# A change to a kernel

A Trainium2 kernel in raw Bass. Each change is traced through the code before it is run; then its result is given, and at the end why.

## The inputs

From the reference program:

~~~python
D_MODEL = 2048
BATCH = 1
SEQ = 256
DEPTH = 1
MIX_WIDTH = D_MODEL
DIFF_WIDTH = MIX_WIDTH // 2
MLA_WIDTH = MIX_WIDTH - DIFF_WIDTH
DIFF_HEAD_DIM = 64
DIFF_V_DIM = 2 * DIFF_HEAD_DIM
DIFF_HEADS = DIFF_WIDTH // DIFF_V_DIM
DIFF_ROT_DIM = DIFF_HEAD_DIM // 4
ROPE_THETA = 500000.0
LAMBDA_INIT_STD = 0.1
MLA_V_DIM = 128
MLA_HEADS = MLA_WIDTH // MLA_V_DIM
MLA_NOPE_DIM = 128
MLA_ROPE_DIM = 64
MLA_ROPE_THETA = 10000.0
Q_LORA_RANK = D_MODEL // 4
KV_LORA_RANK = D_MODEL // 8
D_FF = 4 * D_MODEL
Q_BLOCK = 128
NORM_EPS = 1e-6
N_MOD = 6
DIFF_Q_COLS = DIFF_HEADS * 2 * DIFF_HEAD_DIM
DIFF_K_COLS = DIFF_HEADS * 2 * DIFF_HEAD_DIM
DIFF_V_COLS = DIFF_HEADS * DIFF_V_DIM
IN_COLS = DIFF_Q_COLS + DIFF_K_COLS + DIFF_V_COLS + Q_LORA_RANK + KV_LORA_RANK + MLA_ROPE_DIM
HEAD_DIM = 128
MOBA_HEADS = 8
MOBA_BLOCK = 256
MOBA_TOPK = 3
DSA_HEADS = 8
IDX_HEADS = 16
IDX_DIM = 64
DSA_TOPK_MAX = 256
D_FF_2 = 4 * D_MODEL
ROPE_THETA_2 = 10000.0
Q_CHUNK = 32
RMS_EPS = 1e-6
def setup_inputs(seed=0):
    out = dict(first_inputs(seed))
    for name, value in second_inputs(seed + 1).items():
        if name != "x":
            out[name + "_2"] = value
    return out
def setup_inputs(seed=0):
    import zlib
    import numpy as np
    out = dict(_drawn_inputs(seed))
    spreads = {}
    factors = {'g_norm_mix': 5.476,
     'lambda_q1': 3.966,
     'lambda_k1': 5.527,
     'lambda_q2': 8.0,
     'lambda_k2': 8.0,
     'g_diff_sub': 4.765,
     'g_q_a': 8.0,
     'g_kv_a': 6.742,
     'g_norm_ffn': 2.827,
     'g_pre_mix_2': 2.905,
     'g_post_mix_2': 16.339,
     'g_pre_ffn_2': 49.662,
     'g_post_ffn_2': 89.151}
    for name, (base, spread) in spreads.items():
        noise = np.random.default_rng([zlib.crc32(name.encode()), seed]).standard_normal(out[name].shape)
        drawn = base * np.exp(spread * noise) if base else spread * noise
        out[name] = __import__('jax').numpy.asarray(drawn.astype(out[name].dtype))
    for name, factor in factors.items():
        out[name] = (out[name] * factor).astype(out[name].dtype)
    return out
~~~

## The kernel

This version passes the check below. Parts that the changes do not touch are left out, as marked.

~~~python
from contextlib import ExitStack
import numpy as np
import concourse.bass as bass
from concourse import mybir
ALU = mybir.AluOpType
ACT = mybir.ActivationFunctionType
AX = mybir.AxisListType
F32 = mybir.dt.float32
F32R = mybir.dt.float32r
I32 = mybir.dt.int32
P = 128
D = 2048
S = 256
# ... lines 14 to 31 left out
NC = 512
CHUNK = CK * NC
# ... lines 34 to 51 left out
def constants():
# ... lines 53 to 74 left out
    parts = [("ident", np.eye(P)), ("ones", np.ones((P, P))), ("turn64", turn(64, 32)),
# ... lines 76 to 83 left out
    return np.ascontiguousarray(np.concatenate([m for _, m in parts], 1).astype(np.float32)), at
# ... lines 85 to 97 left out
def build(nc, A, out, at):
# ... lines 99 to 108 left out
    with ctx:
# ... lines 110 to 121 left out
        consts = sb("consts_sb", [P, at["inv_d"][1]])
# ... lines 123 to 137 left out
        ps = ctx.enter_context(nc.psum_tensor("ps", [P, 8, 512], F32))
        def const(name):
            a, b = at[name]
            return consts[:, a:b]
        ident, ones = const("ident"), const("ones")
# ... lines 143 to 150 left out
        mod_rows = work[:, 2, NC:2 * NC]
# ... lines 152 to 182 left out
        ada_used, acc_cleared, seg_reduced, mod_ready = (sem(n) for n in ("ada_used", "acc_cleared", "seg_reduced", "mod_ready"))
# ... lines 184 to 258 left out
        norm_at = {name: i for i, (name, _) in enumerate(NORMS)}
        block = ctx.enter_context(nc.Block())
        @block.sync
        def _(sp):
            def load(dst, src):
                sp.dma_start(dst, src).then_inc(consts_landed, 16)
            load(consts[:, :], A["consts"])
# ... lines 266 to 313 left out
            def slot(n, width=NC):
                return raw[n % RAW][:, 0:CK * width].rearrange("p (t n) -> p t n", n=width)
            def groups(n0, d, w, col, per, t0=0):
                for u in range(2):
                    for c in range(per):
                        n = n0 + u * per + c
                        chunk(n, d, (slot(n), w[:, bass.ds(t0 + CK * c, CK), bass.ds(col + u * NC, NC)]))
            def loop(phase, w, col, pairs, per=FULL):
                n0 = first[phase][0]
                with sp.Fori(0, pairs) as i:
                    groups(n0, i * (2 * per), w, i * (2 * NC) + col, per)
            w = tiled["w_in"]
            for pair in range(2):
                groups(2 * FULL * pair, 0, w, 2 * pair * NC, FULL)
            groups(first["v1"][0], 0, w, 4 * NC, FULL)
            for c in range(FULL):
                n = first["qlat"][0] + c
                chunk(n, 0, (slot(n), w[:, CK * c:CK * c + CK, 6 * NC:7 * NC]))
            for c in range(FULL):
                n = first["kvlat"][0] + c
                rows = w[:, CK * c:CK * c + CK, 7 * NC:7 * NC + 320]
# ... lines 335 to 343 left out
            for c in range(4):
                n = first["kvb"][0] + c
                chunk(n, 0, (slot(n), tiled["w_kv_b"][:, :, c * NC:(c + 1) * NC]))
            for p, (g, q, c) in enumerate(OUT1):
                n = first["out1"][0] + p
                chunk(n, 0, (slot(n), tiled["w_out"][:, CK * c:CK * c + CK, q * NC:(q + 1) * NC]))
                if 2 <= p < 2 * KT - 4:
                    scale_half(p + 4)
            def feed_forward(phase, w1, w2):
                n0 = first[phase][0]
                with sp.Fori(0, QUARTERS) as q:
                    with sp.Fori(0, 2) as i:
                        groups(n0, q * (8 * FULL) + i * (2 * FULL), w1, q * D + i * (2 * NC), FULL)
                    with sp.Fori(0, 2) as i:
                        groups(n0 + 4 * FULL, q * (8 * FULL) + i * (2 * FULL), w2, i * (2 * NC), FULL, q * KT)
# ... lines 359 to 361 left out
            groups(first["v2a"][0], 0, w, 4 * NC, FULL)
            groups(first["qi2"][0], 0, w, 12 * NC, FULL)
            for c in range(FULL):
                n = first["ki2"][0] + c
                rows = w[:, CK * c:CK * c + CK, 14 * NC:14 * NC + 80]
                chunk(n, 0, (slot(n, 144)[:, :, IDX_DIM:144], rows), (slot(n, 144)[:, :, 0:IDX_DIM], rows[:, :, 0:IDX_DIM]))
            loop("qk2b", w, 6 * NC, 2)
            groups(first["v2b"][0], 0, w, 10 * NC, FULL)
            loop("gates", w, 14 * NC + 80, 4)
# ... lines 371 to 374 left out
            for q in range(4):
                sp.wait_ge(y_copied, QT * (q + 1))
                sp.dma_start(out[0][:, q * NC:(q + 1) * NC].rearrange("(t p) n -> p t n", p=P), out_tok[:, :, q * NC:(q + 1) * NC])\
# ... lines 378 to 381 left out
        def _(pool):
# ... lines 383 to 437 left out
        def _(act):
# ... lines 439 to 481 left out
            def warm_root():
                nc.scalar.activation(work[:, 6, 1000:1002], ones[:, 0:2], ACT.Sqrt)
# ... lines 484 to 534 left out
            act.wait_ge(mod_ready, 2)
# ... lines 536 to 644 left out
            act.wait_ge(mod_ready, 5)
# ... lines 646 to 664 left out
            act.wait_ge(mod_ready, 8)
# ... lines 666 to 698 left out
            act.wait_ge(mod_ready, 11)
# ... lines 700 to 707 left out
        def _(dve):
# ... lines 709 to 732 left out
            def finish_row(seg):
                dve.wait_ge(seg_reduced, seg + 1)
                b = VEC["b_ada"] + seg * KT
                V.tensor_tensor(mods[:, seg * KT:(seg + 1) * KT].rearrange("p (j c) -> p j c", c=4),
                                ps[:, 7, :].rearrange("p (c j n) -> p n j c", c=4, j=4)[:, 0],
                                vecs[:, b:b + KT].rearrange("p (j c) -> p j c", c=4), ALU.add).then_inc(mod_ready, 1)
            def finish(seg):
                dve.wait_ge(seg_reduced, seg + 1)
                b = VEC["b_ada"] + seg * KT
                V.tensor_tensor(mods[:, seg * KT:(seg + 1) * KT], ps[:, 5 + seg % 3, 0:KT], vecs[:, b:b + KT], ALU.add).then_inc(mod_ready, 1)
# ... lines 743 to 809 left out
            def root(name, bank=4):
                dve.wait_ge(sum_spread, norm_at[name] + 1)
                inverse_root(ps[:, bank, 0:S], 1.0 / (norm_tiles[name] * P), rstd, rstd2, root_tmp)
# ... lines 813 to 862 left out
            def rope(x, cos, sin, bank=4):
                k, n = ropes[0], x.shape[1]
                ropes[0] += 1
                rot = ps[:, bank:bank + (n + 1) // 2, :].rearrange("p b (j n) -> p (b j) n", n=S)[:, 0:n, :]
# ... lines 867 to 914 left out
            dve.wait_ge(mod_ready, 2)
# ... lines 916 to 952 left out
            group(n0, g0, out=values(vtok(DV)[:, :, 0:NC]), after=diff_step(0, {1: rope_keys(0), 3: rope_keys(1)}))
            group(n0 + FULL, g0 + 1, out=values(vtok(DV)[:, :, NC:2 * NC]), after=diff_step(1, {3: lambda: finish_row(2)}))
# ... lines 955 to 1082 left out
            def third_sum():
                add_squares("ffn", 2)
                dve.wait_ge(mod_ready, 5)
# ... lines 1086 to 1101 left out
            dve.wait_ge(mod_ready, 5)
# ... lines 1103 to 1131 left out
            dve.wait_ge(mod_ready, 8)
# ... lines 1133 to 1174 left out
            def rotated_groups(phase, phase_v, q0, v0, m0, start=None, batches=lambda g: {}, after={}):
# ... lines 1176 to 1180 left out
                for u in range(2):
                    group(n0 + FULL * u, g0 + u, out=values(vtok(v0)[:, :, u * NC:(u + 1) * NC]), batches=batches(4 + u),
# ... lines 1183 to 1240 left out
            def post(name, bank, k):
# ... lines 1242 to 1245 left out
                for q in range(4):
                    tile = slice(4 * q, 4 * q + 4)
                    link(V.tensor_tensor(y[:, tile, :], y[:, tile, :], spread(ps[:, bank, 0:S], 4), ALU.mult))
# ... lines 1249 to 1256 left out
            dve.wait_ge(mod_ready, 11)
# ... lines 1258 to 1271 left out
            def last_segment():
                finish(11)
                dve.wait_ge(mod_ready, 12)
# ... lines 1275 to 1281 left out
        def _(pe):
            M = nc.tensor.matmul
# ... lines 1284 to 1286 left out
            def product(h, l, right, out, start, stop):
                M(out, h, right[:, 0:S], start=start, stop=False)
                M(out, h, right[:, S:2 * S], start=False, stop=False)
                return M(out, l, right[:, 0:S], start=False, stop=stop)
            def group(n, g, per=FULL, d=0, dg=0, src=acts, tile0=0, width=NC, places=(0, 1, 2, 3), fresh=None, middle=None, batches={},
# ... lines 1292 to 1318 left out
            def value_product(out, k, hw, lw, start, stop):
                for t in range(QT):
                    xh, xl = acts[:, k, t * P:(t + 1) * P], acts[:, k, S + t * P:S + (t + 1) * P]
                    M(out(t), xh, hw, start=start, stop=False)
                    M(out(t), xh, lw, start=False, stop=False)
                    last = M(out(t), xl, hw, start=False, stop=stop)
                return last
            def value_group(n, g, middle=None, batches={}, pairs=False, after={}):
                free(g)
                for c in range(FULL):
                    slot = (n + c) % SPLIT
                    pe.wait_ge(lo_ready, n + c + 1)
                    h = hi[slot][:, :].rearrange("p (t n) -> p t n", n=NC)
                    l = lo[slot][:, :].rearrange("p (t n) -> p t n", n=NC)
# ... lines 1333 to 1350 left out
            def turn(matrix, x, g, bank=4):
# ... lines 1352 to 1356 left out
                for b in range(0, n, 2):
                    m = min(2, n - b)
                    last = M(ps[:, bank + b // 2, 0:m * S], const(matrix), x[:, b:b + m, :], start=True, stop=True)
                last.then_inc(turned, 1)
            def reduce_segment(seg, acc):
                pe.wait_ge(ada_used, ADA * KT * (seg + 1))
                if seg >= 3:
                    pe.wait_ge(mod_ready, seg - 2)
                for t in range(KT):
                    last = M(ps[:, 5 + seg % 3, t:t + 1], ada_acc(acc)[:, t * P:(t + 1) * P], ones[:, 0:1], start=True, stop=True)
                last.then_inc(seg_reduced, 1)
            def spread_sum(name, bank=4):
# ... lines 1369 to 1374 left out
                for j in range(tiles):
                    last = M(ps[:, bank, 0:S], ones, sq_sum[:, j, :], start=j == 0, stop=j == tiles - 1)
# ... lines 1377 to 1379 left out
            for k, rows in enumerate(VEC_ROWS):
                m = sum(r for _, r in rows)
# ... lines 1382 to 1385 left out
            M(ps[:, 1, 0:S], ones[0:1, :], pos_f, start=True, stop=True).then_inc(pos_spread, 1)
            pe.wait_ge(lam_row, 1)
            M(ps[:, 2, 0:1], ones[0:1, :], lam_work[0:1, 133:134], start=True, stop=True).then_inc(lam_spread, 1)
# ... lines 1389 to 1399 left out
            for s in range(2):
                for k in range(KT):
                    n = KT * s + k
                    pe.wait_ge(start_landed[n % START], 16 * (n // START + 1))
                    for j in range(4):
                        last = M(ps[32 * j:32 * j + 32, 5 + s, :], silu_wide[:, k, :], start_ring[n % START][:, j * NC:(j + 1) * NC],
# ... lines 1406 to 1409 left out
            def turn_rows(seg):
                pe.wait_ge(rows_copied, seg + 1)
                if seg:
                    pe.wait_ge(mod_ready, seg)
# ... lines 1414 to 1416 left out
            def pair(p):
# ... lines 1418 to 1421 left out
                for j in range(4):
                    last = M(ps[32 * j:32 * j + 32, 6, :], silu_wide[:, k, :],
                             pair_tiles[p % 2][j // 2][:, (j % 2) * NC:(j % 2 + 1) * NC], start=k == 0, stop=k == KT - 1)
# ... lines 1425 to 1430 left out
            def diff_scores(i, t):
# ... lines 1432 to 1437 left out
                for j in range(4):
                    r, tile = slice(DIFF_DH * (j % 2), DIFF_DH * (j % 2 + 1)), 2 * i + j // 2
                    last = M(ps[:, 4 + j % 2, (j // 2) * S:(j // 2 + 1) * S], proj[r, DQ + tile, t * P:(t + 1) * P], proj[r, DK + tile, :],
# ... lines 1441 to 1448 left out
            def diff_values(i):
                pe.wait_ge(pT_ready, 2 * i + 2)
                pe.wait_ge(group_out, first["v1"][1] + 1 + i // 2)
                for j in range(2):
                    for kt in range(QT):
                        last = M(ps[:, 7, j * S:(j + 1) * S], vtok(DV)[:, kt, (2 * i + j) * P:(2 * i + j + 1) * P], diff_pT[:, kt, j, :],
# ... lines 1455 to 1484 left out
            value_group(n0 + FULL, g0 + 1, pairs=True, after=diff_step(1, {2: rows_2}, (mod_ready, 3)))
# ... lines 1486 to 1493 left out
            def head_sums():
                for h in range(2):
                    pe.wait_ge(dn_sq, h + 1)
                    for c in range(HEADS * QT // 2):
                        at = h * HEADS * QT // 2 + c
                        last = M(ps[:, 4, at:at + 1], work[:, h, c * P:(c + 1) * P], ones[:, 0:1], start=True, stop=True)
# ... lines 1500 to 1503 left out
            def head_spread():
                pe.wait_ge(mod_ready, 4)
                pe.wait_ge(roped, 6)
                for h in range(2):
                    pe.wait_ge(dn_diagonal, h + 1)
                    for b in range(2):
                        last = M(ps[:, 4 + 2 * h + b, :], ones, work[:, 2 + h, b * 512:(b + 1) * 512], start=True, stop=True)
# ... lines 1511 to 1518 left out
            for c in range(4):
# ... lines 1520 to 1528 left out
                for q in range(QT):
                    o = out[:, 2 + q, :].rearrange("p (h n) -> p h n", n=P)
                    for t in range(2):
                        xh, xl = acts[:, 12 + t, q * P:(q + 1) * P], acts[:, 12 + t, S + q * P:S + (q + 1) * P]
                        M(o, xh, h[:, t, :, 1, :], start=t == 0, stop=False)
                        M(o, xh, l[:, t, :, 1, :], start=False, stop=False)
                        last = M(o, xl, h[:, t, :, 1, :], start=False, stop=t == 1)
# ... lines 1536 to 1540 left out
            def mla_scores(i, t):
                b = mla_banks(i, t)
                for j in range(4):
                    o = b[:, j % 2, (j // 2) * S:(j // 2 + 1) * S]
                    r = slice(MLA_ROPE * (j % 2), MLA_ROPE * (j % 2 + 1))
                    M(o, proj[:, QN + 4 * i + j, t * P:(t + 1) * P], proj[:, KN + 4 * i + j, :], start=True, stop=False)
                    last = M(o, proj[r, QR + 2 * i + j // 2, t * P:(t + 1) * P], proj[r, KPE, :], start=False, stop=True)
# ... lines 1548 to 1555 left out
            def mla_values(i):
                pe.wait_ge(pT_ready, MLA0 + 2 * i + 2)
                o = mla_out(i)
                for j in range(4):
                    for kt in range(QT):
                        last = M(o[:, j, :], vtok(VM)[:, kt, (4 * i + j) * P:(4 * i + j + 1) * P], pT[:, kt, j, :],
                                 start=kt == 0, stop=kt == QT - 1)
                last.then_inc(pv_done, 1)
            def second_scores():
                mla_values(0)
                pe.wait_ge(group_out, first["out1"][1])
                mla_scores(1, 0)
            def second_tokens():
                pe.wait_ge(o_split, 2)
                mla_scores(1, 1)
            pe.wait_ge(roped, 7)
            pe.wait_ge(group_out, first["kvb"][1] + 2)
            pe.wait_ge(dn_normed, 2)
            mla_scores(0, 0)
            mla_scores(0, 1)
            hooks = {28: lambda: reduce_segment(4, 0), 3: lambda: mla_turn(0, 0), 4: lambda: mla_turn(0, 1), 6: second_scores, 9: second_tokens, 10: lambda: mla_turn(1, 0),
                     12: lambda: mla_turn(1, 1), 13: lambda: mla_values(1)}
            n0, g0 = first["out1"]
            split_ready = {0: 1, 16: 2, 18: 3}
            for p, (g, q, c) in enumerate(OUT1):
                if p == out1_first[g]:
                    free(g0 + g)
                if p in split_ready:
                    pe.wait_ge(o_split, split_ready[p])
                pe.wait_ge(lo_ready, n0 + p + 1)
                slot = (n0 + p) % SPLIT
                h = hi[slot][:, :].rearrange("p (t n) -> p t n", n=NC)
                l = lo[slot][:, :].rearrange("p (t n) -> p t n", n=NC)
                out = out_banks(g0 + g)
                for t in range(CK):
                    k = CK * c + t
                    for j in range(4):
                        js = slice(j * P, (j + 1) * P)
                        last = product(h[:, t, js], l[:, t, js], acts[:, k, :], out[:, j, :], p == out1_first[g] and t == 0 and j % 2 == 0,
                                       p == out1_last[g] and t == CK - 1 and j % 2 == 1)
                last.then_inc(weights_used, 1)
                if p in hooks:
                    hooks[p]()
            def step_scores(i, t):
                if i == 0:
                    pe.wait_ge(x_updated, 4)
                    pe.wait_ge(shift_roped, 8 + 2 + 1)
                    pe.wait_ge(ix_relu, BATCHES)
                    if t:
                        pe.wait_ge(mod_ready, 10)
                elif t:
                    pe.wait_ge(o_stored, 4 + i)
                b = step_banks(i, t)
                for j in range(4):
                    last = M(b[:, j % 2, (j // 2) * S:(j // 2 + 1) * S], proj[:, QUERY[i] + j, t * P:(t + 1) * P], proj[:, KEYS[i] + j, :],
                             start=True, stop=True)
                last.then_inc(scored, 1)
            def step_turn(i, t):
                pe.wait_ge(probs_ready, 2 * (STEP0 + i) + t + 1)
                b = step_banks(i, t)
                for kt in range(QT):
                    for j in range(4):
                        last = nc.tensor.transpose(b[:, kt, j * P:(j + 1) * P], scores[t][:, PLACE[j], kt * P:(kt + 1) * P], ident)
                last.then_inc(p_turned, 1)
            def step_values(i):
                pe.wait_ge(pT_ready, 2 * (STEP0 + i) + 2)
                pe.wait_ge(group_out, first["gates"][1])
                o, v = step_out(i), vtok((MV, SV)[i // 2])
                for j in range(4):
                    for kt in range(QT):
                        h = 4 * (i % 2) + j
                        last = M(o[:, j, :], v[:, kt, h * P:(h + 1) * P], pT[:, kt, j, :], start=kt == 0, stop=kt == QT - 1)
                last.then_inc(pv_done, 1)
            def step_hooks(i):
                def at_0():
                    if i == 0:
                        reduce_segment(9, 1)
                    step_scores(i, 0)
                return [{0: at_0, 2: lambda: step_scores(i, 1), 7: lambda: step_turn(i, 0)},
                        {0: lambda: step_turn(i, 1), 3: lambda: step_values(i)}]
            def stats(buf, begin, end, width=1, tile0=0):
                for j in range(4):
                    for t in range(QT):
                        right = ones[:, 0:1] if width == 1 else pair_cols[:, tile0 + j, :]
# ... lines 1640 to 1645 stand in the diff
                pe.wait_ge(sq_ready, piece0[name] + 4)
                stats(sq_piece[1], False, True).then_inc(stat_ready, 1)
            def piece_stats(name, q, width=1):
                pe.wait_ge(sq_ready, piece0[name] + q + 1)
                stats(stat_piece[q], q == 0, q == 3, width, 4 * q).then_inc(stat_read, 1)
            spreads = [0]
            def spread_root(out):
# ... lines 1653 to 1660 stand in the diff
                        group(n0 + FULL * u, g0 + u, FULL, dq * (8 * FULL) + i * (2 * FULL), dq * 8 + i * 2, fresh=fresh if u == 0 else None)
                with pe.Fori(0, 2) as i:
                    for u in range(2):
                        group(n0 + (4 + u) * FULL, g0 + 4 + u, FULL, dq * (8 * FULL) + i * (2 * FULL), dq * 8 + i * 2, src=f_acts,
                              fresh={KT - 4: (group_out, dq * 8 + (g0 + 4))} if u == 0 else None)
            def feed_forward(phase, name, after):
                n0, g0 = first[phase]
                with pe.Fori(0, QUARTERS - 1) as q:
                    quarter(n0, g0, q, normed_pieces(name))
                if phase == "ff1":
                    for seg in (5, 6, 7):
                        reduce_segment(seg, seg - 5)
                e = QUARTERS - 1
                n0, g0 = n0 + 8 * FULL * e, g0 + 8 * e
                with pe.Fori(0, 2) as i:
                    for u in range(2):
                        group(n0 + FULL * u, g0 + u, FULL, i * (2 * FULL), i * 2)
# ... lines 1678 to 1686 stand in the diff
                    pe.wait_ge(wi_copied, 1)
                else:
                    pe.wait_ge(ix_relu, b)
                for j in range(4):
                    h = h0 + j
                    r = slice(IDX_DIM * (h % 2), IDX_DIM * (h % 2 + 1))
                    last = M(ps[:, 6 + j % 2, (j // 2) * S:(j // 2 + 1) * S], proj[r, QI + h // 2, t * P:(t + 1) * P], tables[r, 3, :],
                             start=True, stop=True)
                last.then_inc(ix_scored, 1)
            def rotated_groups(phase, phase_v, q0, fresh=None, start=None, batches=lambda g: {}, after={}):
                n0, g0 = first[phase]
                for g in range(4):
                    group(n0 + FULL * g, g0 + g, fresh=fresh if g == 0 else None, batches=batches(g), after=after if g == 0 else {},
                          middle=None if g else start)
                n1, g1 = first[phase_v]
                for u in range(2):
                    value_group(n1 + FULL * u, g1 + u, batches=batches(4 + u))
            rotated_groups("qk2a", "v2a", MQ, normed_pieces("premix"), after={2: lambda: reduce_segment(8, 0)})
            n0, g0 = first["qi2"]
            for u in range(2):
                group(n0 + FULL * u, g0 + u)
            n0, g0 = first["ki2"]
            group(n0, g0, width=P + IDX_HEADS, places=(0, 2))
            def start_index():
                pe.wait_ge(group_out, first["ki2"][1] + 1)
                for t in range(QT):
                    last = nc.tensor.transpose(ps[:, 6, t * IDX_HEADS:(t + 1) * IDX_HEADS], tables[0:IDX_HEADS, 2, t * P:(t + 1) * P],
                                               ident[0:IDX_HEADS, 0:IDX_HEADS])
                last.then_inc(wi_turned, 1)
            rotated_groups("qk2b", "v2b", SQ, None, start_index, index_batches)
            n0, g0 = first["gates"]
            for g in range(2 * STEPS):
                group(n0 + g * FULL, g0 + g, after=step_hooks(g // 2)[g % 2])
# ... lines 1720 to 1734 stand in the diff
                    for j in range(4):
                        last = nc.tensor.transpose(ps[:, 4 * t + q, j * P:(j + 1) * P], xT[:, 4 * q + j, t * P:(t + 1) * P], ident)
                    last.then_inc(y_turned, 1)
_INS = ["x", "c", "positions", "w_ada", "b_ada", "g_norm_mix", "w_in", "lambda_q1", "lambda_k1", "lambda_q2", "lambda_k2",
        "g_diff_sub", "g_q_a", "w_q_b", "g_kv_a", "w_kv_b", "w_out", "g_norm_ffn", "w_ff1", "w_ff2", "g_final", "c_2",
        "w_ada_2", "b_ada_2", "g_pre_mix_2", "g_post_mix_2", "w_in_2", "w_moba_out_2", "w_dsa_out_2", "w_o_2",
        "g_pre_ffn_2", "g_post_ffn_2", "w_ff1_2", "w_ff2_2"]
def kernel(**inputs):
    import concourse.bacc as bacc
    from concourse.bass_utils import run_bass_kernel_spmd
    nc = bacc.Bacc("TRN2", target_bir_lowering=False, num_devices=1)
    arrays, aps = {}, {}
    table, at = constants()
    given = {name: np.ascontiguousarray(inputs[name]) for name in _INS}
    given["consts"] = table
    for name, a in given.items():
        arrays[f"in_{name}"] = a
        aps[name] = nc.dram_tensor(f"in_{name}", a.shape, mybir.dt.from_np(a.dtype), kind="ExternalInput").ap()
    out = nc.dram_tensor("out", (1, S, D), F32, kind="ExternalOutput").ap()
    build(nc, aps, out, at)
    r = run_bass_kernel_spmd(nc, [arrays], core_ids=[0])
    return r.results[0]["out"]
~~~

## The check

Each version is built for the chip and then run in the instruction-level simulator with its race detector on. The run must end, and the outputs must be finite and agree with the reference within bounds. A version can fail by a data race, a semaphore race, a deadlock, NaN or inf, wrong values, a read of memory that it has not written, or a refusal by the build. The simulator fills memory that was never written with NaN and refuses most reads of bytes that still belong to an earlier tile. The race detector takes semaphore waits and drains, with what follows from them, as order. Queue order serves between TensorE's matmuls and transposes, except in the row-tile case below; on another engine it does not order a compute instruction's write after an earlier compute instruction's read, whatever the distance. It also counts as data races, when nothing orders them, two engines on one PSUM bank and 32-partition quadrant, reads included; two matmuls from different row tiles of one tiling mode into one bank and quadrant; and two Pool instructions in which different Q7 cores both read or both write the same 16 partitions, the cores being counted from each operand's start partition. A wait on an engine's compute instruction covers its earlier compute instructions. Most reads of SBUF or PSUM bytes last written under another tensor's name are refused, padding included.

## Change 1, to the kernel above

~~~diff
--- before.py
+++ after.py
@@ -1640,6 +1640,9 @@
                         last = M(ps[:, 4, t * width:(t + 1) * width], buf[:, j, t * P:(t + 1) * P], right,
                                  start=begin and j == 0 and t == 0, stop=end and j == 3 and t == QT - 1)
                 return last
+            def stay_warm(bank, n):
+                for _ in range(n):
+                    M(ps[:, bank, :], ones, consts[:, 0:NC], start=True, stop=True)
             def added_stats(name):
                 pe.wait_ge(sq_added, adds0[name] + 2)
                 stats(sq_sum, True, False)
@@ -1653,8 +1656,12 @@
                 spreads[0] += 1
                 pe.wait_ge(rs_diagonal, spreads[0])
                 M(out, ones, diagonal.rearrange("p t n -> p (t n)"), start=True, stop=True).then_inc(rs_spread, 1)
+            pe.wait_ge(mod_ready, 5)
+            stay_warm(6, 2)
             added_stats("ffn")
+            stay_warm(6, 1)
             spread_root(ps[:, 5, 0:S])
+            stay_warm(6, 3)
             def quarter(n0, g0, dq, fresh=None, last=False):
                 with pe.Fori(0, 2) as i:
                     for u in range(2):
@@ -1678,9 +1685,13 @@
                 for q in range(4):
                     group(n0 + (4 + q) * FULL, g0 + 4 + q, src=f_acts, fresh={KT - 4: (group_out, g0 + 4)} if q == 0 else None, after=after(q))
             feed_forward("ff1", "ffn", lambda q: {4: lambda: piece_stats("final", q - 1, 2)} if q else {})
+            pe.wait_ge(mod_ready, 8)
+            stay_warm(6, 4)
             piece_stats("final", 3, 2)
+            stay_warm(6, 3)
             spread_root(ps[:, 5, 0:S])
             spread_root(ps[:, 4, 0:S])
+            stay_warm(6, 1)
             def index_batch(b):
                 t, h0 = b // 4, 4 * (b % 4)
                 if b == 0:
@@ -1720,15 +1731,26 @@
             loop("moba", 2, HALF, fresh={0: (o_split, 4), 4: (o_split, 5)})
             loop("dsa", 2, HALF, 8, fresh={0: (o_split, 6), 4: (o_split, 7)})
             loop("o2", 2, fresh={4 * q: (o_split, 8 + q) for q in range(4)})
+            pe.wait_ge(mod_ready, 10)
+            stay_warm(7, 4)
             added_stats("post")
+            stay_warm(7, 1)
             spread_root(ps[:, 5, 0:S])
             reduce_segment(10, 2)
             for q in range(4):
                 piece_stats("preffn", q)
+                if q < 3:
+                    stay_warm(7, 1)
+            stay_warm(7, 1)
             spread_root(ps[:, 5, S:2 * S])
+            stay_warm(7, 3)
             feed_forward("ff2", "preffn", lambda q: {} if q else {3: lambda: reduce_segment(11, 0)})
+            pe.wait_ge(mod_ready, 12)
+            stay_warm(6, 2)
             added_stats("postffn")
+            stay_warm(6, 1)
             spread_root(ps[:, 7, 0:S])
+            stay_warm(6, 2)
             for q in range(4):
                 pe.wait_ge(x_updated, 8 + q + 1)
                 for t in range(QT):
~~~

### Trace

1. The diff, hunk by hunk.
- Hunk 1 adds `stay_warm(bank, n)`: n matmuls with stationary `ones`, moving `consts[:, 0:NC]`, output `ps[:, bank, :]` and start=True, stop=True. It has no increment.
- Hunk 2, before ff1: PE wait on `mod_ready` 5, then bank 6 matmuls, 2 + 1 + 3, around `added_stats("ffn")` and the spread into bank 5.
- Hunk 3, after ff1: wait on `mod_ready` 8, then bank 6, 4 + 3 + 1.
- Hunk 4, after o2: wait on `mod_ready` 10, then bank 7: 4, 1, one after each of pieces 0 to 2, 1, 3. After ff2: wait on `mod_ready` 12, then bank 6: 2, 1, 2.

2. Operands. `ones` is [128, 128] F32. `consts[:, 0:512]` is [128, 512] F32, and the output is [128, 512] F32, exactly one 2 KiB bank. `head_spread` issues the same form, `M(ps[:, 4 + 2 * h + b, :], ones, work[...512 columns])`. TensorE reads SBUF and writes PSUM, so memories and sizes are legal.
Is `consts` at least 512 wide? The printed parts start with ident, ones and turn64, 128 columns each if turn64 is a full matrix, which makes 384. More parts follow up to `inv_d`, on lines left out. `S`-wide data is not in question here, and nothing printed makes the table narrower than 512. The bytes come from `load(consts[:, :], A["consts"])`, the whole tensor under its own name. PE has been using `ident` and `ones` from that load since the start of its program. One DMA fills all columns, so the first read of any of them is already ordered.

3. Do the new start=True matmuls clear somebody's accumulation? The Trainium skill's PSUM page says that the first matmul's flag clears the bits of the whole 2 KiB bank on the quadrants written, and only that bank. `stats` accumulates in `ps[:, 4, ...]`, with start only at `begin and j == 0 and t == 0`. For preffn the group stays open over q = 0..3, and `stay_warm(7, 1)` falls between its pieces. Bank 7 is not bank 4, so the bits of bank 4 stay. The same holds for "final", open while bank 6 is written.

4. Do weight groups use banks 5 to 7? In ff1 `reduce_segment` for 5, 6, 7 writes `ps[:, 5 + seg % 3, ...]`, banks 7, 5, 6, between quarters, with no wait on a group's evacuation. `piece_stats` writes bank 4 inside group hooks. In a passing kernel those writes cannot meet group outputs, so groups hold banks 0 to 3. No group result lies in 6 or 7.

5. Hunk 2: who last touched bank 6? Hook 28 of out1 runs `reduce_segment(4, 0)`: 5 + 4 % 3 = 6. The reader is `finish(4)`, `ps[:, 5 + seg % 3, 0:KT]`, which increments `mod_ready`. Each segment adds one, so segment 4 brings it to 5. PE waits for exactly 5, hence the DVE read has completed. Earlier users (MLA scores, turns, outputs) had to be clear of bank 6 before p = 28; PE waits `o_split` 3 at p = 18. The new wait is the one thing that orders the new write after `finish(4)`, and its number is right.
Can the wait hang? DVE's `third_sum` itself has `dve.wait_ge(mod_ready, 5)`, and another such wait follows. `finish(4)` therefore precedes the third sum's use of the modulation. It needs only `seg_reduced` 5, issued by PE at p = 28. Where the root for ffn stands is left out, but the hook with the squares comes first. Nothing printed makes `finish(4)` depend on `added_stats`.

6. After it, DVE reads banks 4 and 5 for the statistics and the spread, while PE writes bank 6: different banks. During ff1, `reduce_segment(7, 2)` writes bank 6 after the warm matmuls. Both are TensorE, and the PSUM page states that PSUM writes land in issue order. All the warm matmuls use the full array rows, so no row tiles arise among them.

7. Hunk 3. Segments 5, 6, 7 are read by `finish` from banks 7, 5, 6; the last makes `mod_ready` 8. The PE wait of 8 covers the bank 6 read and the earlier ones. Their `seg_reduced` increments were issued before the last quarter, so the DVE side can progress without anything after the new wait; DVE's own wait on 8 stands before the second layer's work. The exact line of `finish(7)` is left out.
Next, `spread_root` writes banks 5 and 4, and the last warm matmul writes 6. Then `reduce_segment(8, 0)` writes 5 + 8 % 3 = 7. Bank 6 is next used by `start_index` and `index_batch`, both on PE, and their readers wait `wi_turned` or `ix_scored`. The 16-row transpose follows many groups later and is in the same queue as the warm writes; a full-height matmul is not a row tile of its tiling mode.

8. Hunk 4, bank 7 before "post". Users since segment 8: `finish(8)`, index scores on 6 + j % 2, and the steps' scores, turns and outputs. `step_scores(0, 0)` waits `ix_relu` for all batches; (0, 1) waits `mod_ready` 10, because segment 9 sits in bank 5. So the new wait for 10 is already met.
Is the last step's output possibly still being read? `step_out(3)` holds the second half of the DSA values. The dsa loop waits `(o_split, 6)` and `(o_split, 7)`, and its matmuls consume the split of that output, so the PSUM read precedes them by data. The o2 loop waits further, up to `o_split` 11. The step's turned probabilities in PSUM were copied before `pT_ready`, which `step_values(3)` waited for. The warm write comes after all of these.

9. Should bank 7 be 6 here? `reduce_segment(10, 2)` writes 5 + 10 % 3 = 6, and DVE reads it in `finish(10)` at some time during the following pieces. The added matmuls there all name bank 7, so they miss that read. The spread for preffn goes to bank 5, columns S to 2S, and post reads its spread from `ps[:, bank, 0:S]`; bank 7 is not involved. In ff2 `reduce_segment(11, 0)` writes bank 7 after the warm matmuls, on the same engine.

10. After ff2. Bank 6 was last read by `finish(10)` (11), bank 7 by `finish(11)` (12). Waiting for 12 covers both. Does 12 come without PE's later work? `last_segment` runs `finish(11)`, which needs only `seg_reduced` 12, issued in the last quarter's q = 0 group. Its call line is left out. It is a separate function, in the manner of the hooks that run within groups. A hang would need DVE to enter the postffn root first. The old code writes bank 7 in `spread_root(ps[:, 7, 0:S])` with no `mod_ready` wait, so `finish(11)` lies before `rs_diagonal` in any case; a gap remains only between the statistics and that point.

11. Tail. `stay_warm(6, 2)` precedes the transposes into `ps[:, 4 * t + q, ...]`. Bank 6 is t = 1, q = 2, on the same engine, start-to-finish order. The copies wait on `y_turned`. DVE reads bank 7 while PE writes bank 6. The values are overwritten and never read.

12. Weighing. No output depends on a warm result, every bank chosen is idle, and the semaphore thresholds match the segments. The riskiest access is the first warm write to bank 6 after `reduce_segment(4, 0)`; `pe.wait_ge(mod_ready, 5)` closes it. The remaining doubt is the unseen placement of `last_segment` and `finish(7)` against the new waits. The forecast is a pass.

Verdict before the run: it passes the check (chance of passing: 90 in 100).

### Result

The version passed the check. It also gave the right result on a Trainium2 chip.

## Why change 1 passed

A near version failed with a data race:

~~~text
PsumBankConflict: PSUM bank conflict (core 0): PE WRITE(ps) and the earlier DVE READ(ps) both use PSUM bank 6, partitions 0-31, and nothing orders them: the earlier instruction is DVE instruction #400 and engine PE is only synchronized with DVE instructions through #393.
Prior Instruction I-5638 : DVE TensorTensor wait:S[seg_reduced]>=5 out=[dt.float32@mods_set+64:[[192, 128], [1, 16]]] in=[dt.float32@ps_set+3072:[[4096, 128], [1, 16]], dt.float32@vecs_set+215:[[343, 128], [1, 16]]] op=AluOpType.add  update:S[mod_ready]++1
[cut]
~~~

From that version to this one:

~~~diff
--- before.py
+++ after.py
@@ -1657,4 +1657,5 @@
                 pe.wait_ge(rs_diagonal, spreads[0])
                 M(out, ones, diagonal.rearrange("p t n -> p (t n)"), start=True, stop=True).then_inc(rs_spread, 1)
+            pe.wait_ge(mod_ready, 5)
             stay_warm(6, 2)
             added_stats("ffn")
~~~

The easiest place to break is the first `stay_warm(6, 2)` before `added_stats("ffn")`. Bank 6 was last filled by `reduce_segment(4, 0)` (5 + 4 % 3 = 6), and DVE reads it in `finish(4)`, the fifth increment of `mod_ready`. The line `pe.wait_ge(mod_ready, 5)` makes PE wait for that read.

The near version differs only by lacking this line. Its message names DVE #400, a TensorTensor that waits `seg_reduced` >= 5, reads `ps_set+3072` (6 × 512, so bank 6) over 16 columns and increments `mod_ready`: this is `finish(4)`. PE was ordered with DVE only through #393.

The rule comes from the message: two engines on one bank and quadrant, unordered, are a conflict. The PSUM page of the Trainium skill supports it for the chip, where an overlap raises `PSUM_COLLISION` and can spoil the read. Without the warm matmuls, the printed code between `reduce_segment(4, 0)` and ff1 puts statistics in bank 4 and the spread in bank 5, so it needed no such wait.

The same pattern holds later: 8 covers `finish(7)` on bank 6, and 12 covers `finish(10)` on bank 6. Around segment 10 the code moves to bank 7, away from the `finish(10)` read. Dropping those other waits or moving those banks is not run.

The trace in hindsight. The forecast was right. Step 5 decided it: it named `finish(4)` on bank 6 and value 5 as "the one thing that orders the new write", which the near version's message confirms. Steps 7 to 10 recount correctly: segments 5, 6, 7 in banks 7, 5, 6; segment 9 in bank 5; segment 10 in bank 6; `o_split` up to 11. 

Step 2 rested on an unseen width of `consts`, step 4 on an inference about group banks, and steps 5, 7 and 10 on left-out DVE lines around `finish(4)`, `finish(7)` and `last_segment`. The pass settles that the new waits do not hang, that the table holds 512 columns, and that the checker finds no bank conflict. The separate chip run gave the right result.

To carry over. When filler matmuls are added to a PSUM bank, find the last access to that bank and quadrant by each other engine, reads included, and check that PE is ordered after it, for example by a wait for the increment of that access or of a later compute instruction on the same engine. Waits that reach only earlier instructions do not cover it, even when the filler's output is never used.
